# A change to a kernel

A Trainium2 kernel in Tile. Each change is traced through the code before it is run; then its result is given, and at the end why.

## The inputs

From the reference program:

~~~python
D_MODEL = 1024
BATCH = 1
SEQ = 1024
DEPTH = 2
CHUNK = 64
N_A_LAYERS = max(1, DEPTH // 2)
N_B_LAYERS = DEPTH - N_A_LAYERS
A_HEADS = 16
A_HEAD_DIM = D_MODEL // A_HEADS
A_LEFT_CHUNKS = 8
A_BAND = (A_LEFT_CHUNKS + 1) * CHUNK
A_MAX_REL = 2 * CHUNK
B_HEADS = 16
B_NOPE_DIM = 64
B_ROPE_DIM = 32
B_V_DIM = 64
B_Q_LORA = 384
B_KV_LORA = 256
ROPE_THETA = 10000.0
Q_BLOCK = 128
FFN_DIM = 2816
CONV_WIDTH = 3
NORM_EPS = 1e-6
NEG_INF = -1e30
kernel_name = "yoco_chunkrel_mla_convffn_adaln"
_drawn_inputs = setup_inputs
def setup_inputs(seed: int = 0) -> dict:
    key = jax.random.key(seed)
    ks = iter(jax.random.split(key, 40))
    D = D_MODEL
    def nrm(shape, scale):
        return jax.random.normal(next(ks), shape, jnp.float32) * scale
    def gain(shape):
        return 1.0 + nrm(shape, 0.02)
    x = nrm((BATCH, SEQ, D), 1.0)
    c = nrm((BATCH, D), 1.0)
    positions = (jnp.arange(SEQ, dtype=jnp.int32)[None, :]
                 + jax.random.randint(next(ks), (BATCH, 1), 0, 4096, dtype=jnp.int32))
    return {
        "x": x,
        "c": c,
        "positions": positions,
        "mod_w": nrm((DEPTH, D, 6 * D), 0.5 * D ** -0.5),
        "mod_b": nrm((DEPTH, 6 * D), 0.02),
        "norm1_g": gain((DEPTH, D)),
        "norm2_g": gain((DEPTH, D)),
        "a_wqkv": nrm((N_A_LAYERS, D, 3 * A_HEADS * A_HEAD_DIM), D ** -0.5),
        "a_wo": nrm((N_A_LAYERS, A_HEADS * A_HEAD_DIM, D), (A_HEADS * A_HEAD_DIM) ** -0.5),
        "a_rel_bias": nrm((N_A_LAYERS, A_HEADS, 2 * A_MAX_REL + 1), 0.5),
        "kv_mod_w": nrm((D, 2 * D), 0.5 * D ** -0.5),
        "kv_mod_b": nrm((2 * D,), 0.02),
        "kv_norm_g": gain((D,)),
        "b_wdkv": nrm((D, B_KV_LORA), D ** -0.5),
        "b_kv_lat_norm_g": gain((B_KV_LORA,)),
        "b_wuk": nrm((B_KV_LORA, B_HEADS * B_NOPE_DIM), B_KV_LORA ** -0.5),
        "b_wuv": nrm((B_KV_LORA, B_HEADS * B_V_DIM), B_KV_LORA ** -0.5),
        "b_wkr": nrm((D, B_ROPE_DIM), D ** -0.5),
        "b_wdq": nrm((N_B_LAYERS, D, B_Q_LORA), D ** -0.5),
        "b_q_norm_g": gain((N_B_LAYERS, B_Q_LORA)),
        "b_wuq": nrm((N_B_LAYERS, B_Q_LORA, B_HEADS * B_NOPE_DIM), B_Q_LORA ** -0.5),
        "b_wqr": nrm((N_B_LAYERS, B_Q_LORA, B_HEADS * B_ROPE_DIM), B_Q_LORA ** -0.5),
        "b_wo": nrm((N_B_LAYERS, B_HEADS * B_V_DIM, D), (B_HEADS * B_V_DIM) ** -0.5),
        "f_win": nrm((DEPTH, D, 2 * FFN_DIM), D ** -0.5),
        "f_conv_w": nrm((DEPTH, CONV_WIDTH, 2 * FFN_DIM), CONV_WIDTH ** -0.5),
        "f_conv_b": nrm((DEPTH, 2 * FFN_DIM), 0.02),
        "f_wout": nrm((DEPTH, FFN_DIM, D), FFN_DIM ** -0.5),
        "final_g": gain((D,)),
    }
def setup_inputs(seed=0):
    import zlib
    import numpy as np
    out = dict(_drawn_inputs(seed))
    spreads = {}
    factors = {'norm1_g': 8.0,
     'norm2_g': 6.308,
     'a_rel_bias': 3.32,
     'kv_mod_b': 8.0,
     'kv_norm_g': 8.0,
     'b_kv_lat_norm_g': 34.917,
     'b_wkr': 3.607,
     'b_q_norm_g': 8.0,
     'b_wqr': 3.593,
     'f_conv_b': 6.956,
     'final_g': 9.873}
    for name, (base, spread) in spreads.items():
        noise = np.random.default_rng([zlib.crc32(name.encode()), seed]).standard_normal(out[name].shape)
        drawn = base * np.exp(spread * noise) if base else spread * noise
        out[name] = __import__('jax').numpy.asarray(drawn.astype(out[name].dtype))
    for name, factor in factors.items():
        out[name] = (out[name] * factor).astype(out[name].dtype)
    return out
~~~

## The kernel

This version passes the check below. Parts that the changes do not touch are left out, as marked.

~~~python
import math
from contextlib import ExitStack
import numpy as np
import concourse.bass as bass
import concourse.tile as tile
from concourse import mybir
from concourse.masks import make_identity
from concourse._compat import with_exitstack
F32 = mybir.dt.float32
F32R = mybir.dt.float32r
I32 = mybir.dt.int32
AF = mybir.ActivationFunctionType
ALU = mybir.AluOpType
PSUM = bass.MemoryType.PSUM
DRAM = bass.MemoryType.DRAM
P = 128
D = 1024
S = 1024
KT = D // P
HF = 512
NF = 22
EPS = 1e-6
NEG = -1e30
SH1, SC1, G1, SH2, SC2, G2 = range(6)
LEAD = 12
class Fill:
    def __init__(self):
        self.q, self.credit = [], 0.0
    def add(self, gens, due=0):
        self.q += [(g, due) for g in gens]
    def step(self):
        while self.q:
            try:
                next(self.q[0][0])
                return True
            except StopIteration:
                self.q.pop(0)
        return False
    def pull(self, n):
        self.credit += n
        while self.credit >= 1:
            self.credit -= 1
            if not self.step():
                self.credit = 0.0
    def until(self, u):
        while any(d <= u for _, d in self.q):
            if not self.step():
                break
            self.credit -= 1
# ... lines 50 to 57 left out
):
    nc = tc.nc
    V, A, G, T = nc.vector, nc.scalar, nc.gpsimd, nc.tensor
    load = nc.sync.dma_start
    ctx.enter_context(tc.manual_schedule(engines={mybir.EngineType.PE}))
    def pool(name, bufs=1, **kw):
        return tc.tile_pool(name=name, bufs=bufs, reuse_waits="tile", **kw)
    def halves(hf):
        return slice(hf * HF, (hf + 1) * HF)
    cp = ctx.enter_context(pool("cp"))
    hp_ = ctx.enter_context(pool("hnp"))
    dp = ctx.enter_context(tc.tile_pool(name="dp", bufs=1, space=DRAM))
    h0_d = dp.tile([KT, P, S], F32, name="h0_d")
    o_d = [dp.tile([2, KT, P, S], F32, name=f"o_d{l}") for l in range(2)]
    ident = cp.tile([P, P], F32, name="ident")
    make_identity(nc, ident)
    ones = cp.tile([P, P], F32, name="ones")
    G.memset(ones, 1.0)
    def vec(name, src, shape):
        t = cp.tile(shape, F32, name=name)
        load(t, src)
        return t
# ... lines 80 to 82 left out
    cact = cp.tile([P, KT], F32, name="cact")
    A.activation(cact, c_in, AF.Tanh, scale=0.5)
    V.scalar_tensor_tensor(cact, cact, 1.0, c_in, op0=ALU.add, op1=ALU.mult)
    V.tensor_scalar(cact, cact, 0.5, None, op0=ALU.mult)
    mods = cp.tile([P, 112], F32, name="mods")
    def mod(l, j):
        return mods[:, l * 48 + j * 8 : l * 48 + j * 8 + 8]
    def matvec(mp, stage, srcs, per, tag, nacc):
        acc = mp.tile([P, 512], F32, tag=tag, name="macc", bufs=nacc)
        for i, src in enumerate(srcs):
            t = mp.tile([P, per, 512], F32, tag=tag + "w", name="mw", bufs=stage)
            load(t, src)
            for j in range(per):
                kt = i * per + j
                if kt == 0:
                    V.tensor_scalar(acc, t[:, j], cact[:, 0:1], None, op0=ALU.mult)
                else:
                    V.scalar_tensor_tensor(acc, t[:, j], cact[:, kt : kt + 1], acc, op0=ALU.mult, op1=ALU.add)
        return acc
    def columns(ps, acc):
        for i in range(4):
            T.matmul(ps[:, i : i + 1], acc[:, i * P : (i + 1) * P], ones[:, 0:1], start=True, stop=True)
    def mod_rest(mp, psf, ch, nacc=1):
        acc = matvec(mp, 4 - nacc, [mod_r[ch, :, k : k + 1, :] for k in range(KT)], 1, "mr", nacc)
        def finish():
            ps = psf()
            columns(ps, acc)
            m0 = 16 + 4 * ch
            V.tensor_tensor(mods[:, m0 : m0 + 4], ps[:, 0:4], mb[:, m0 : m0 + 4], op=ALU.add)
        return finish
    def gain(name, g, sc):
        t = cp.tile([P, KT], F32, name=name)
        V.scalar_tensor_tensor(t, sc, 1.0, g, op0=ALU.add, op1=ALU.mult)
        return t
    def move(dst, src):
        load(dst.bitcast(F32), src.bitcast(F32))
    def loader(st_pool, w_pool, width, nst, nw, tag="w"):
        def go(src, n):
            st = st_pool.tile([P, width], F32, tag="wst", name="wst", bufs=nst)
            load(st[:, :n], src)
            h = w_pool.tile([P, width], F32R, tag=tag + "H", name="wH", bufs=nw)
            lo = w_pool.tile([P, width], F32R, tag=tag + "L", name="wL", bufs=nw)
            A.copy(h[:, :n], st[:, :n])
            G.tensor_tensor(lo[:, :n], st[:, :n], h[:, :n].bitcast(F32), op=ALU.subtract)
            return h, lo
        return go
    def gemm_k(ps, w, aH, aL, k, nk):
        for i, (lhs, rhs) in enumerate(((w[0], aH), (w[0], aL), (w[1], aH))):
            T.matmul(ps, lhs[:, k * P : (k + 1) * P], rhs(k), start=k == 0 and i == 0, stop=k == nk - 1 and i == 2)
    def gemm(ps, w, a, nk=KT, hook={}):
        for k in range(nk):
            gemm_k(ps, w, a[0], a[1], k, nk)
            if k in hook:
                hook[k]()
    def gemm_gen(psf, wf, a, nk, post):
        w = wf()
        ps = psf()
        for k in range(nk):
            gemm_k(ps, w, a[0], a[1], k, nk)
            if k == nk - 1:
                post(ps)
            yield
    def split(h, lo, src, eh, el):
        if eh is A:
            A.copy(h, src)
        else:
            eh.tensor_copy(h, src)
        el.tensor_tensor(lo, src, h.bitcast(F32), op=ALU.subtract)
    def tmp512(np_):
        return np_.tile([P, HF], F32, tag="nt", name="nt", bufs=4)
    def square_into(np_, acc, src, first):
        if first:
            A.activation(acc, src, AF.Square)
        else:
            sq = tmp512(np_)
            A.activation(sq, src, AF.Square)
            V.tensor_tensor(acc, acc, sq, op=ALU.add)
    def refine(r, v, t):
        V.tensor_tensor(t, r, r, op=ALU.mult)
        V.tensor_tensor(t, t, v, op=ALU.mult)
        V.tensor_scalar(t, t, -0.5, 1.5, op0=ALU.mult, op1=ALU.add)
        V.tensor_tensor(r, r, t, op=ALU.mult)
    def rstd_of(np_, psf, acc, dim):
        ps = psf()
        for n in range(4):
            T.matmul(ps[:, n : n + 1], acc[:, n * P : (n + 1) * P], ones[:, 0:1], start=True, stop=True)
        v, r, t = (np_.tile([P, 4], F32, tag=f"n4{z}", name="n4", bufs=1) for z in "vrt")
# ... lines 170 to 176 left out
        def spread():
            ps = psf()
            for n in range(4):
                ns = slice(n * P, (n + 1) * P)
                T.matmul(ps[:, ns], ones, dg[:, ns], start=True, stop=True)
            A.copy(acc, ps)
        return spread
    def rstd_col(pl, ss):
        V.tensor_scalar(ss, ss, 1.0 / D, EPS, op0=ALU.mult, op1=ALU.add)
        rs = pl.tile([P, 1], F32, tag="rs", name="rs", bufs=2)
        rt = pl.tile([P, 1], F32, tag="rt", name="rt", bufs=2)
        A.activation(rt, ss, AF.Sqrt)
        V.reciprocal(rs, rt)
        refine(rs, ss, rt)
        return rs
    def hn_tiles(hf):
        return (
            hp_.tile([P, KT, HF], F32R, tag=f"hnH{hf}", name=f"hnH{hf}"),
            hp_.tile([P, KT, HF], F32R, tag=f"hnL{hf}", name=f"hnL{hf}"),
        )
    def modulate(np_, h, hf, rstd, gv, sh):
        tH, tL = hn_tiles(hf)
        for k in range(KT):
            t1 = tmp512(np_)
            V.tensor_tensor(t1, h[hf][k], rstd, op=ALU.mult)
            t2 = tmp512(np_)
            A.activation(t2, t1, AF.Identity, bias=sh[:, k : k + 1], scale=gv[:, k : k + 1])
            split(tH[:, k], tL[:, k], t2, A if k % 4 else V, G if k % 4 else V)
        return tH, tL
    def act(hn_):
        return (lambda k: hn_[0][:, k, :], lambda k: hn_[1][:, k, :])
    def scores(ap, pss, npP, i, k0, score, in1, scale, cneg):
        n = P * (i + 1 - k0)
        sp = 1 if n <= HF else 2
        w = n // sp
        pt = ap.tile([P, n], F32, tag="p", name="p", bufs=npP)
        m = ap.tile([P, 2], F32, tag="m", name="m", bufs=4)
        for z in range(sp):
            s = pss.tile([P, HF], F32, tag="s", name="s")
            score(s[:, :w], i, k0 * P + z * w, w)
            V.tensor_tensor_reduce(
                out=pt[:, z * w : (z + 1) * w], in0=s[:, :w], in1=in1(n, z, sp, w),
                scale=1.0, scalar=-3e38, op0=ALU.add, op1=ALU.max, accum_out=m[:, z : z + 1],
            )
        nm = ap.tile([P, 1], F32, tag="nm", name="nm", bufs=4)
        if sp == 1:
            V.tensor_scalar(nm, m[:, 0:1], -scale, None, op0=ALU.mult)
        else:
            V.scalar_tensor_tensor(nm, m[:, 0:1], m[:, 1:2], cneg, op0=ALU.max, op1=ALU.mult)
        l = ap.tile([P, 1], F32, tag="l", name="l", bufs=4)
        A.activation(pt, pt, AF.Exp, bias=nm, scale=scale, accum_out=l)
        rl = ap.tile([P, 1], F32, tag="rl", name="rl", bufs=4)
        V.reciprocal(rl, l)
        G.tensor_scalar(pt, pt, rl, 1.0, op0=ALU.mult, op1=ALU.mult)
        return pt, k0
    def slot_groups(j, kt_lo):
        i0, i1 = 2 * j, 2 * j + 1
        both = list(range(kt_lo(i1), i0 + 1))
        single = [(k, 0) for k in range(kt_lo(i0), kt_lo(i1))] + [(i1, 1)]
        groups = [[(k, b) for k in both[g : g + 2] for b in range(2)] for g in range(0, len(both), 2)]
        if len(groups[-1]) == 2 and len(single) <= 2:
            groups[-1] += single
        else:
            groups.append(single)
        return groups
    def attention(units, ap, pss, pst, pso, npP, npT, kt_lo, env, scale, skew, fill, rate, before, begin, done, lead=0):
        cneg = ap.tile([P, 1], F32, tag="cneg", name="cneg")
        G.memset(cneg, -scale)
        pts, queue, pos = {}, [], {}
        def emit_s(u, b):
            if u < len(units):
                score, in1, _ = env(units[u])
                i = 2 * units[u][1] + b
                pts.setdefault(u, [None, None])[b] = scores(ap, pss, npP, i, kt_lo(i), score, in1, scale, cneg)
        def emit_t(u, gr):
            pT = pst.tile([P, HF], F32, tag="t", name="pT")
            for q, (k, b) in enumerate(gr):
                pt, k0 = pts[u][b]
                T.transpose(pT[:, q * P : (q + 1) * P], pt[:, (k - k0) * P : (k - k0 + 1) * P], ident)
            w = len(gr) * P
            tt = ap.tile([P, 2, HF], F32R, tag="pT", name="pTs", bufs=npT)
            A.copy(tt[:, 0, :w], pT[:, :w])
            V.tensor_tensor(tt[:, 1, :w], pT[:, :w], tt[:, 0, :w].bitcast(F32), op=ALU.subtract)
            return tt
        def emit_v(u, gr, tt, first, last):
            if first:
                pos[u] = pso.tile([P, HF], F32, tag="o", name="po")
            po = pos[u]
            vst = env(units[u])[2]
            mms, q = [], 0
            while q < len(gr):
                k, b = gr[q]
                nq = 2 if q + 1 < len(gr) and gr[q + 1][0] == k else 1
                mms += [(k, b, nq, q, z) for z in range(2)]
                q += nq
            for n, (k, b, nq, q, z) in enumerate(mms):
                T.matmul(
                    po[:, b * P : (b + nq) * P], vst(k), tt[:, z, q * P : (q + nq) * P],
                    start=first and n == 0, stop=last and n == len(mms) - 1, skip_group_check=True,
                )
            if last:
                tmp = ap.tile([P, 256], F32, tag="otmp", name="otmp", bufs=1)
                A.copy(tmp[0:64, :], po[64:128, 0:256])
                done(units[u], lambda dst: V.tensor_tensor(dst, po[0:64, 0:256], tmp[0:64, :], op=ALU.add))
                del pts[u]
        before(0)
        begin(0)
        fill.pull(lead)
        emit_s(0, 0)
        emit_s(0, 1)
        for u in range(len(units)):
            groups = slot_groups(units[u][1], kt_lo)
            r = rate(u)
            for gi, gr in enumerate(groups):
                if gi == 0:
                    if u + 1 < len(units):
                        fill.until(u + 1)
                        before(u + 1)
                    emit_s(u + 1, 0)
                if gi == min(1, len(groups) - 1):
                    emit_s(u + 1, 1)
                tt = emit_t(u, gr)
                fill.pull(r / 2)
                queue.append((u, gr, tt, gi == 0, gi == len(groups) - 1))
                if len(queue) > skew:
                    emit_v(*queue.pop(0))
                if gi == 0 and u:
                    begin(u)
                fill.pull(r / 2)
        while queue:
            emit_v(*queue.pop(0))
            fill.pull(1)
    def store_o(ap, l, pair, j, oF, rows):
        oh = ap.tile([P, 256], F32R, tag="oh", name="oh", bufs=1)
        ol = ap.tile([P, 256], F32R, tag="ol", name="ol", bufs=1)
        split(oh[rows], ol[rows], oF[rows], V, G)
        ts = slice(j * 256, (j + 1) * 256)
        move(o_d[l][0, pair, rows, ts], oh[rows])
        move(o_d[l][1, pair, rows, ts], ol[rows])
# ... lines 316 to 319 left out
    pp = pro.enter_context(pool("pro"))
    psp = pro.enter_context(pool("psp", space=PSUM))
    xts, pend_x = [], []
    for i in range(S // P):
        xt = pp.tile([P, D], F32, tag=f"xt{i}", name="xt")
        load(xt, x[i * P : (i + 1) * P, :])
        xts.append(xt)
    for xt in xts:
        sq = pp.tile([P, D], F32, tag="sq", name="sq", bufs=2)
        ss = pp.tile([P, 1], F32, tag="ss", name="ss", bufs=2)
        A.activation(sq, xt, AF.Square)
        s8 = pp.tile([P, 8], F32, tag="s8", name="s8", bufs=2)
        V.tensor_reduce(s8, sq.rearrange("p (a b) -> p a b", a=8), axis=mybir.AxisListType.X, op=ALU.add)
        V.tensor_reduce(ss, s8, axis=mybir.AxisListType.X, op=ALU.add)
        rs = rstd_col(pp, ss)
        V.tensor_scalar(xt, xt, rs, None, op0=ALU.mult)
    hn = [hn_tiles(hf) for hf in range(2)]
    accs = [psp.tile([P, HF], F32, tag=f"a{n}", name="acc") for n in range(6)]
    g1v = cp.tile([P, KT], F32, name="ga1")
    w0 = {}
    def pro_gemm(k):
        for n in range(6):
            which, hf = (1, 2, 0)[n // 2], n % 2
            a = act(hn[hf])
            gemm_k(accs[n], w0[which], a[0], a[1], k, KT)
    for q in range(4):
# ... lines 346 to 352 left out
        ps = psp.tile([P, HF], F32, tag="x", name="psm", bufs=2)
# ... lines 354 to 358 left out
        for k in (2 * q, 2 * q + 1):
            for hf in range(2):
                ps = psp.tile([P, 4, P], F32, tag="x", name="psx", bufs=2)
# ... lines 362 to 371 left out
    pi = pp.tile([P, P], I32, name="pi")
    load(pi, positions)
    rc = pp.tile([P, 1], F32, name="rc")
    load(rc, inv_freq)
    ang = pp.tile([P, P], F32, name="ang")
    V.tensor_copy(ang, pi)
    V.tensor_scalar(ang, ang, rc, None, op0=ALU.mult)
    nn = pp.tile([P, P], F32, name="nn")
    big = 1.5 * 2.0**23
    V.tensor_scalar(nn, ang, 1.0 / (2 * math.pi), None, op0=ALU.mult)
    V.tensor_scalar(nn, nn, big, None, op0=ALU.add)
# ... lines 383 to 389 left out
    hpi = pp.tile([P, 1], F32, name="hpi")
    G.memset(hpi, math.pi / 2)
    tr = pp.tile([P, 3, P], F32, name="tr")
# ... lines 393 to 396 left out
    trig_d = dp.tile([3, 16, S], F32, name="trig_d")
# ... lines 398 to 401 left out
    with ExitStack() as st:
# ... lines 403 to 405 left out
        psg = lambda: psA.tile([P, HF], F32, tag="g", name="pg", bufs=2)
        class Tagged:
            def __init__(self, tag, bufs):
                self.tag, self.bufs = tag, bufs
            def tile(self, shape, dt, tag, name):
                return psA.tile(shape, dt, tag=self.tag, name=name, bufs=self.bufs)
        pss, pst, pso = Tagged("s", 3), Tagged("t", 2), Tagged("o", 1)
        heads, biases, later = {}, {}, []
        def stack(ps, tiles):
            for e in range(2):
                t, t2 = tiles[e]
                r, o = slice(64 * e, 64 * e + 64), slice(64 - 64 * e, 128 - 64 * e)
                A.copy(t[r, :], ps[r, :])
                V.tensor_tensor(t[o, :], ps[r, :], t[r, :].bitcast(F32), op=ALU.subtract)
                if t2 is not None:
                    move(t2[r, :], t[o, :])
                    move(t2[o, :], t[r, :])
        def new_heads(pair):
            ka = [ap.tile([P, S], F32R, tag="KA", name="KA", bufs=4) for _ in range(2)]
            vst = ap.tile([P, KT, 2, P], F32R, tag="vst", name="vst", bufs=2)
            heads[pair] = ([[None, None], [None, None]], [[None, None], [None, None]], ka, vst)
        def take(pair, which, hf, ps):
            qa, qb, ka, vst = heads[pair]
            if which == 0:
                for e in range(2):
                    qa[e][hf] = ap.tile([P, HF], F32R, tag="QA", name="QA", bufs=6)
                    qb[e][hf] = ap.tile([P, HF], F32R, tag="QB", name="QB", bufs=6)
                stack(ps, [(qa[e][hf], qb[e][hf]) for e in range(2)])
            elif which == 1:
                stack(ps, [(ka[e][:, halves(hf)], None) for e in range(2)])
            else:
                vf = ap.tile([P, HF], F32, tag="vf", name="vf", bufs=2)
                A.copy(vf, ps)
                later.append((vf, vst, hf))
        def v_turn():
            while later:
                vf, vst, hf = later.pop(0)
                pT = pst.tile([P, 4, P], F32, tag="t", name="pvT")
                for q in range(4):
                    T.transpose(pT[:, q], vf[:, q * P : (q + 1) * P], ident)
                for e in range(2):
                    hi = vst[:, hf * 4 : hf * 4 + 4, e, 0:64]
                    A.copy(hi, pT[:, :, 64 * e : 64 * e + 64])
                    V.tensor_tensor(
                        vst[:, hf * 4 : hf * 4 + 4, e, 64:128], pT[:, :, 64 * e : 64 * e + 64], hi.bitcast(F32),
                        op=ALU.subtract,
                    )
        def pair_gens(pair):
            ws = {}
            def wf(which):
                if which not in ws:
                    ws[which] = load_w(wqkv[8 * which + pair], 1024)
                return ws[which]
            def one(which, hf):
                if which == 1 and hf == 0:
                    new_heads(pair)
                for i, _ in enumerate(
                    gemm_gen(psg, lambda: wf(which), act(hn[hf]), KT, lambda ps: take(pair, which, hf, ps))
                ):
                    if i == 3:
                        v_turn()
                    yield
            return [one(w, hf) for hf in range(2) for w in (1, 0, 2)]
        def kt_lo(i):
            return max(0, i - 4)
        def load_bias(pair):
            biases[pair] = []
            for e in range(2):
                bt = ap.tile([P, 640], F32, tag="bias", name="bias", bufs=2)
                load(bt, rel[2 * pair + e])
                G.tensor_scalar(bt, bt, 8.0, 1.0, op0=ALU.mult, op1=ALU.mult)
                G.memset(bt[64:128, 0:64], NEG)
                G.memset(bt[0:64, 576:640], NEG)
                biases[pair].append(bt)
        def env(unit):
            pair, j, e = unit
            qa, qb, ka, vst = heads[pair]
            bias = biases[pair][e]
            def score(dst, i, c0, w):
                hf, qi = divmod(i, 4)
                qs, ks = slice(qi * P, (qi + 1) * P), slice(c0, c0 + w)
                T.matmul(dst, qa[e][hf][:, qs], ka[e][:, ks], start=True, stop=False)
                T.matmul(dst, qb[e][hf][:, qs], ka[e][:, ks], start=False, stop=True)
            def in1(n, z, sp, w):
                return bias[:, 640 - n + z * w : 640 - n + (z + 1) * w]
            return score, in1, lambda k: vst[:, k, e, :]
        oFs, fill, mfin = {}, Fill(), []
        def before(u):
            pair, j, e = units[u]
            if j == 0 and e == 0:
                load_bias(pair)
            if u and j % 2 == 0 and e == 0:
                v_turn()
        def begin(u):
            pair, j, e = units[u]
            if j == 0 and e == 0:
                if pair < 7:
                    gens = pair_gens(pair + 1)
                    fill.add(gens[:3], 8 * pair + 8)
                    fill.add(gens[3:], 8 * pair + 12)
                if mfin:
                    mfin.pop()()
                mfin.append(mod_rest(mp, psg, pair))
        def done(unit, add):
            pair, j, e = unit
            if e == 0:
                oFs[j] = ap.tile([P, 256], F32, tag="oF", name="oF", bufs=2)
            add(oFs[j][64 * e : 64 * e + 64, :])
            if e == 1:
                store_o(ap, 0, pair, j, oFs[j], slice(0, P))
        new_heads(0)
        for n in (0, 4, 2, 1, 5, 3):
            take(0, (1, 2, 0)[n // 2], n % 2, accs[n])
        units = [(pair, j, e) for pair in range(8) for j in range(4) for e in range(2)]
        attention(units, ap, pss, pst, pso, 4, 5, kt_lo, env, 0.125, 2, fill, lambda u: 2.5, before, begin, done, LEAD)
        mfin.pop()()
    def new_h(pl):
        return [[pl.tile([P, HF], F32, tag=f"h{hf}_{m}", name=f"h{hf}_{m}") for m in range(KT)] for hf in range(2)]
    def mix_tail(hT, l, wo, init, np_):
        hn = [None, None]
        with ExitStack() as st:
            sp = st.enter_context(pool(f"wo{l}"))
            psw = st.enter_context(pool(f"psw{l}", space=PSUM))
            psg = lambda: psw.tile([P, HF], F32, tag="g", name="pwo", bufs=3)
            init(sp, psw)
            o = []
            for hf in range(2):
                tH, tL = hn_tiles(hf)
                for k in range(KT):
                    move(tH[:, k], o_d[l][0, k, :, halves(hf)])
                    move(tL[:, k], o_d[l][1, k, :, halves(hf)])
                o.append((tH, tL))
            gv = gain(f"gm{l}", ng[:, 2 + l], mod(l, SC2))
            acc = [np_.tile([P, HF], F32, tag=f"acc{hf}", name="acc") for hf in range(2)]
            lw = loader(wp, sp, 1024, 2, 5, "wo")
            ws = {}
            def norm(hf, psf):
                spread = rstd_of(np_, psf, acc[hf], D)
                def rest():
                    spread()
                    hn[hf] = modulate(np_, hT, hf, acc[hf], gv, mod(l, SH2))
                return rest
            order = [(m, hf) for b in (0, 4) for hf in range(2) for m in range(b, b + 4)]
            for n, (m, hf) in enumerate(order):
                if m not in ws:
                    ws[m] = lw(wo[m], 1024)
                ps = psg()
                gemm(ps, ws[m], act(o[hf]))
                V.scalar_tensor_tensor(hT[hf][m], ps, mod(l, G1)[:, m : m + 1], hT[hf][m], op0=ALU.mult, op1=ALU.add)
                square_into(np_, acc[hf], hT[hf][m], m == 0)
                if n == 12:
                    rest = norm(0, psg)
                if n == 13:
                    rest()
            return hn, lambda psf: norm(1, psf)
    def ffn(hT, l, hn, norm1, fp, psf, extra, tail):
        cw = fp.tile([P, 3, 44], F32, name="cw")
        load(cw, conv_w[:, l])
        cb = fp.tile([P, 44], F32, name="cb")
        load(cb, conv_b[:, l])
        psg = lambda: psf.tile([P, HF], F32, tag="g", name="pg", bufs=2)
# ... lines 567 to 589 left out
        def tile_gen(f, z, hf):
            if hf == 0:
                ws[f, z] = load_w(win[l, f, z], 1024)
                us[f, z] = psf.tile([P, 2, HF], F32, tag="s", name="pu", bufs=3)
                ys[f, z] = fp.tile([P, S], F32, tag=f"y{z}", name="y", bufs=1)
                if z == 1:
                    gs[f] = tuple(fp.tile([P, S], F32R, tag="g" + n, name="g" + n, bufs=3) for n in "HL")
# ... lines 597 to 607 left out
        def wout_tile(fs, m, hf):
            ms, ts = slice(m * P, (m + 1) * P), halves(hf)
            ps = psg()
            mms = [(wos[f][i], gs[f][j], ts) for f in fs for i, j in ((0, 0), (0, 1), (1, 0))]
            for i, (lhs, rhs, t) in enumerate(mms):
                T.matmul(ps, lhs[:, ms], rhs[:, t], start=i == 0, stop=i == len(mms) - 1)
            V.scalar_tensor_tensor(hT[hf][m], ps, mod(l, G2)[:, m : m + 1], hT[hf][m], op0=ALU.mult, op1=ALU.add)
# ... lines 615 to 617 left out
        for n, (f, z, hf) in enumerate(order):
# ... lines 619 to 638 left out
        for n, (fs, m, hf) in enumerate(wq):
# ... lines 640 to 642 left out
    qg = vec("qg", q_g, [P, 3])
    n_st = ctx.enter_context(ExitStack())
    hT = new_h(n_st.enter_context(pool("h0")))
    npool = n_st.enter_context(pool("norm0"))
    def init_x(sp, psw):
        for hf in range(2):
            xs = []
            for n in range(4):
                xt = sp.tile([P, D], F32, tag="xr", name="xr", bufs=4)
                load(xt, x[(4 * hf + n) * P : (4 * hf + n + 1) * P, :])
                xs.append(xt)
            for k in range(KT):
                ps = psw.tile([P, 4, P], F32, tag="x", name="psx", bufs=4)
                for n in range(4):
                    T.transpose(ps[:, n], xs[n][:, k * P : (k + 1) * P], ident)
                if k % 2:
                    V.tensor_copy(hT[hf][k], ps.rearrange("p a b -> p (a b)"))
                else:
                    A.copy(hT[hf][k], ps.rearrange("p a b -> p (a b)"))
    hn, norm1 = mix_tail(hT, 0, a_wo, init_x, npool)
    hkv = [None, None]
    acc = [npool.tile([P, HF], F32, tag=f"acc{hf}", name="acc") for hf in range(2)]
# ... lines 665 to 669 left out
        gkv, nxt = [], []
        def norm_kv(hf, psf):
            spread = rstd_of(npool, psf, acc[hf], D)
            def rest():
                spread()
                if not gkv:
                    gkv.append(gain("gkv", ng[:, 4], mods[:, 104:112]))
                hkv[hf] = modulate(npool, hT, hf, acc[hf], gkv[0], mods[:, 96:104])
            return rest
        def tail0(hf, m, n, psg):
            square_into(npool, acc[hf], hT[hf][m], m == 0)
            load(h0_d[m, :, halves(hf)], hT[hf][m])
            if n == 9:
                nxt.append(norm_kv(0, psg))
            if n == 11:
                nxt.pop()()
# ... lines 686 to 689 left out
    cos = bp.tile([P, S], F32, name="cos")
    sin = bp.tile([P, S], F32, name="sin")
# ... lines 692 to 695 left out
    ckH = bp.tile([P, 2, S], F32R, name="ckH")
    ckL = bp.tile([P, 2, S], F32R, name="ckL")
# ... lines 698 to 701 left out
    def rope(pl, src, hf, dH, dL):
        ts = halves(hf)
        raw = pl.tile([P, HF], F32, tag="rraw", name="rraw")
        A.copy(raw, src)
        sh = pl.tile([P, HF], F32, tag="rsh", name="rsh")
        V.stream_shuffle(sh, raw, mask=swap)
        V.tensor_tensor(raw, raw, cos[:, ts], op=ALU.mult)
        V.tensor_tensor(sh, sh, sin[:, ts], op=ALU.mult)
        V.tensor_tensor(raw, raw, sh, op=ALU.add)
        split(dH, dL, raw, V, G)
    vgrp = {}
    def v_gen(g, load_b, psg):
        vt = hp_.tile([P, KT, 4, P], F32R, tag="hnH0" if g % 2 == 0 else "hnL0", name="vt")
# ... lines 715 to 729 left out
    with ExitStack() as st:
        kp = st.enter_context(pool("kv"))
        psk = st.enter_context(pool("psk", space=PSUM))
        psg = lambda: psk.tile([P, HF], F32, tag="g", name="pg", bufs=4)
        psn = lambda: psk.tile([P, HF], F32, tag="n", name="pn", bufs=2)
        def latent(hn_, w, raw, la, first, hook):
            ps = psg()
            gemm(ps, w, act(hn_), KT, hook)
            A.activation(la if first else raw, ps, AF.Square)
            if not first:
                V.tensor_tensor(la, la, raw, op=ALU.add)
            V.tensor_copy(raw, ps)
        def finish(hf, raws, la, gv, dim, dst):
            spread = rstd_of(npool, psn, la, dim)
            def rest():
                spread()
                dH, dL = dst()
                ts = halves(hf)
                for m, raw in enumerate(raws):
                    V.tensor_tensor(raw, raw, la, op=ALU.mult)
                    A.activation(raw, raw, AF.Identity, scale=gv[:, m : m + 1])
                    split(dH[:, m, ts], dL[:, m, ts], raw, V, V)
            return rest
        stash = {}
        def first_of(name, fn):
            return lambda: stash.__setitem__(name, fn())
        def then(name, *more):
            def go():
                stash.pop(name)()
                for f in more:
                    f()
            return go
# ... lines 762 to 764 left out
        def ck_finish(hf):
            return lambda: finish(hf, *ckr[hf], latg, 256, lambda: (ckH, ckL))
        def hn1_make(hf):
            def go():
                hn1[hf] = modulate(npool, hT, hf, acc[hf], gb1, mod(1, SH1))
            return go
# ... lines 771 to 774 left out
        for hf in range(2):
            raws = [kp.tile([P, HF], F32, tag=f"ck{hf}{m}", name="ckraw") for m in range(2)]
            la = kp.tile([P, HF], F32, tag=f"la{hf}", name="la", bufs=1)
# ... lines 778 to 781 left out
            kr = kp.tile([P, HF], F32, tag=f"kr{hf}", name="kr")
# ... lines 783 to 788 left out
        def cq_tiles():
            if not cq:
                cq.append(hp_.tile([P, 4, S], F32R, tag="hnH1", name="cqH"))
                cq.append(hp_.tile([P, 4, S], F32R, tag="hnL1", name="cqL"))
            return cq
        qraw = []
        def cq_finish(hf):
            return lambda: finish(hf, *qraw[hf], qg, 384, cq_tiles)
# ... lines 797 to 800 left out
        for hf in range(2):
            raws = [kp.tile([P, HF], F32, tag=f"cq{hf}{m}", name="cqraw") for m in range(3)]
            la = kp.tile([P, HF], F32, tag=f"la{hf}", name="la", bufs=1)
# ... lines 804 to 808 left out
        def k_rope(hf):
            rope(kp, krr[hf], hf, cqH[:, 3, halves(hf)], cqL[:, 3, halves(hf)])
# ... lines 811 to 814 left out
        for n, _ in enumerate(vg0):
# ... lines 816 to 819 left out
        for _ in vg1:
# ... lines 821 to 823 left out
    wb = b_st.enter_context(pool("wb", side="right"))
    load_b = loader(wb, wb, 512, 2, 3)
    with ExitStack() as st:
        ap = st.enter_context(pool("attB"))
        psB = st.enter_context(pool("psB", space=PSUM))
        psg = lambda: psB.tile([P, HF], F32, tag="g", name="pg", bufs=2)
        class TaggedB:
            def __init__(self, tag, bufs):
                self.tag, self.bufs = tag, bufs
            def tile(self, shape, dt, tag, name):
                return psB.tile(shape, dt, tag=self.tag, name=name, bufs=self.bufs)
        pss, pst, pso = TaggedB("s", 3), TaggedB("t", 2), TaggedB("o", 1)
        mask = ap.tile([P, 576], F32, name="mask")
        G.memset(mask, 0.0)
        G.memset(mask[0:64, 512:576], NEG)
        qrs, heads = {}, {}
        def qr_gen(g):
            w = load_b(wqr[g], 384)
            qrs[g] = [None, None]
            for hf in range(2):
                ts = halves(hf)
                qh = ap.tile([P, HF], F32R, tag=f"qrH{hf}", name="qrH", bufs=1)
                ql = ap.tile([P, HF], F32R, tag=f"qrL{hf}", name="qrL", bufs=1)
                qrs[g][hf] = (qh, ql)
                yield from gemm_gen(
                    psg, lambda: w, (lambda k: cqH[:, k, ts], lambda k: cqL[:, k, ts]), 3,
                    lambda ps: rope(ap, ps, hf, qh, ql),
                )
        def head_gen(pair):
            hs = []
            for e in range(2):
                t = {n: ap.tile([P, S], F32R, tag="t" + n, name="t" + n, bufs=3) for n in ("qH", "qL", "kH", "kL")}
# ... lines 856 to 863 left out
            heads[pair] = hs
            def put(which, hf, ps):
                ts = halves(hf)
                for e in range(2):
                    t = heads[pair][e]
                    r = slice(64 * e, 64 * e + 64)
                    dH, dL = t[which + "H"], t[which + "L"]
                    A.copy(dH[0:64, ts], ps[r, :])
                    V.tensor_tensor(dL[0:64, ts], ps[r, :], dH[0:64, ts].bitcast(F32), op=ALU.subtract)
            for which, src, n, (cH, cL) in (("k", wuk, 2, (ckH, ckL)), ("q", wuq, 3, (cqH, cqL))):
                w = load_b(src[pair], n * P)
                for hf in range(2):
# ... lines 876 to 879 left out
                    )
        def env(unit):
            pair, j, e = unit
            vt, t = vgrp[pair // 2], heads[pair][e]
            def score(dst, i, c0, w):
                qs, ks = slice(i * P, (i + 1) * P), slice(c0, c0 + w)
                for n, (a, b) in enumerate((("qH", "kH"), ("qL", "kH"), ("qH", "kL"))):
                    T.matmul(dst, t[a][0:96, qs], t[b][0:96, ks], start=n == 0, stop=n == 2)
            def in1(n, z, sp, w):
                return mask[:, 576 - w : 576] if z == sp - 1 else mask[:, 0:w]
            return score, in1, lambda k: vt[:, k, 2 * (pair % 2) + e, :]
        fill = Fill()
        def before(u):
            pair, j, e = units[u]
            return
        def begin(u):
            pair, j, e = units[u]
            if j:
                return
            g = pair // 2
            if e == 0:
                if pair % 2 == 0 and 1 <= g + 1 < 4 and g:
                    fill.add([v_gen(g + 1, load_b, psg)], 8 * pair + 16)
                if pair % 2 == 1 and g + 1 < 4:
                    fill.add([qr_gen(g + 1)], 8 * pair + 4)
            elif pair < 7:
                fill.add([head_gen(pair + 1)], 8 * pair + 8)
        def done(unit, add):
            pair, j, e = unit
            oF = ap.tile([P, 256], F32, tag="oF", name="oF", bufs=2)
            rows = slice(64 * e, 64 * e + 64)
            add(oF[rows, :])
            store_o(ap, 1, pair, j, oF, rows)
        for gen in (qr_gen(0), head_gen(0)):
            for _ in gen:
                pass
        units = [(pair, j, e) for pair in range(8) for e in range(2) for j in range(4)]
        attention(units, ap, pss, pst, pso, 4, 4, lambda i: 0, env, 96.0**-0.5, 2, fill, lambda u: 1.1, before, begin, done)
    b_st.close()
    wp = ctx.enter_context(pool("wp2", side="right"))
    load_w = loader(wp, wp, 1024, 2, 3)
    n2 = ctx.enter_context(ExitStack())
    npool = n2.enter_context(pool("norm1"))
    hT = new_h(n2.enter_context(pool("h1")))
    def init_h(sp, psw):
        for hf in range(2):
            for m in range(KT):
                load(hT[hf][m], h0_d[m, :, halves(hf)])
    hn, norm1 = mix_tail(hT, 1, b_wo, init_h, npool)
    with ExitStack() as st:
        fp = st.enter_context(pool("ffn1"))
        psf = st.enter_context(pool("psf1", space=PSUM))
        fg = fp.tile([P, D], F32, name="fg")
        load(fg, final_g)
        def final(hf):
            for q in range(4):
                ps = psf.tile([P, 2, HF], F32, tag="s", name="pfin", bufs=3)
# ... lines 937 to 939 left out
                junk = fp.tile([P, S], F32, tag=f"y{q % 2}", name="junk", bufs=1)
                ss = npool.tile([P, 1], F32, tag="ss", name="ss", bufs=2)
                A.activation(junk, u, AF.Square, accum_out=ss)
                rs = rstd_col(npool, ss)
                ot = fp.tile([P, S], F32, tag="gH" if q % 2 else "gL", name="ot", bufs=3)
# ... lines 945 to 947 left out
        def tail1(hf, m, n, psg):
            if n == 9:
                final(0)
            if n == 15:
                final(1)
        ffn(hT, 1, hn, norm1, fp, psf, [], tail1)
def _layout(i):
    f = np.ascontiguousarray
    def cols(a):
        return f(a.reshape(a.shape[0] // P, P, -1).transpose(1, 0, 2)) if a.ndim == 2 else f(a.reshape(-1, P).T)
    def stat(w, n=P):
        k, m = w.shape
        return f(w.reshape(k // P, P, m // n, n).transpose(2, 1, 0, 3).reshape(m // n, P, k // P * n))
# ... lines 961 to 970 left out
    return {
# ... lines 972 to 985 left out
        "wkr": stat(np.tile(i["b_wkr"], (1, 4)))[0],
# ... lines 987 to 996 left out
        "inv_freq": f(np.tile(inv, 8)[:, None]),
    }
_OUT = ((1, S, D), "float32")
def kernel(**inputs):
# ... lines 1001 to 1004 left out
    for name, a in _layout({k: np.asarray(v) for k, v in inputs.items()}).items():
        a = np.ascontiguousarray(a)
        arrays[f"in_{name}_dram"] = a
        args.append(nc.dram_tensor(f"in_{name}_dram", a.shape, mybir.dt.from_np(a.dtype), kind="ExternalInput").ap())
    o = nc.dram_tensor("out_dram", (S, D), F32, kind="ExternalOutput").ap()
# ... lines 1010 to 1014 left out
~~~

## The check

Each version is built for the chip and then run in the instruction-level simulator with its race detector on. The run must end, and the outputs must be finite and agree with the reference within bounds. A version can fail by a data race, a semaphore race, a deadlock, NaN or inf, wrong values, a read of memory that it has not written, or a refusal by the build. The simulator fills memory that was never written with NaN and refuses most reads of bytes that still belong to an earlier tile. Tile gives a tile its slot at its first write; tiles of one tag take their slots in the order in which the code first writes them, while other ready work may be reordered; a deadlock over slots is found when the kernel is built. The race detector takes semaphore waits and drains, with what follows from them, as order. Queue order serves between TensorE's matmuls and transposes, except in the row-tile case below; on another engine it does not order a compute instruction's write after an earlier compute instruction's read, whatever the distance. It also counts as data races, when nothing orders them, two engines on one PSUM bank and 32-partition quadrant, reads included; two matmuls from different row tiles of one tiling mode into one bank and quadrant; and two Pool instructions in which different Q7 cores both read or both write the same 16 partitions, the cores being counted from each operand's start partition. A wait on an engine's compute instruction covers its earlier compute instructions. Most reads of SBUF or PSUM bytes last written under another tensor's name are refused, padding included.

## Change 1, to the kernel above

~~~diff
--- before.py
+++ after.py
@@ -205,11 +205,12 @@
         return tH, tL
     def act(hn_):
         return (lambda k: hn_[0][:, k, :], lambda k: hn_[1][:, k, :])
-    def scores(ap, pss, npP, i, k0, score, in1, scale, cneg):
+    def scores(ap, pss, npP, npS, i, k0, score, in1, scale, cneg):
         n = P * (i + 1 - k0)
         sp = 1 if n <= HF else 2
         w = n // sp
-        pt = ap.tile([P, n], F32, tag="p", name="p", bufs=npP)
+        small = npS and n <= HF
+        pt = ap.tile([P, n], F32, tag="ps" if small else "p", name="p", bufs=npS if small else npP)
         m = ap.tile([P, 2], F32, tag="m", name="m", bufs=4)
         for z in range(sp):
             s = pss.tile([P, HF], F32, tag="s", name="s")
@@ -239,7 +240,7 @@
         else:
             groups.append(single)
         return groups
-    def attention(units, ap, pss, pst, pso, npP, npT, kt_lo, env, scale, skew, fill, rate, before, begin, done, lead=0):
+    def attention(units, ap, pss, pst, pso, npP, npS, npT, kt_lo, env, scale, skew, fill, rate, before, begin, done, lead=0, reach=4):
         cneg = ap.tile([P, 1], F32, tag="cneg", name="cneg")
         G.memset(cneg, -scale)
         pts, queue, pos = {}, [], {}
@@ -247,7 +248,7 @@
             if u < len(units):
                 score, in1, _ = env(units[u])
                 i = 2 * units[u][1] + b
-                pts.setdefault(u, [None, None])[b] = scores(ap, pss, npP, i, kt_lo(i), score, in1, scale, cneg)
+                pts.setdefault(u, [None, None])[b] = scores(ap, pss, npP, npS, i, kt_lo(i), score, in1, scale, cneg)
         def emit_t(u, gr):
             pT = pst.tile([P, HF], F32, tag="t", name="pT")
             for q, (k, b) in enumerate(gr):
@@ -279,25 +280,41 @@
                 A.copy(tmp[0:64, :], po[64:128, 0:256])
                 done(units[u], lambda dst: V.tensor_tensor(dst, po[0:64, 0:256], tmp[0:64, :], op=ALU.add))
                 del pts[u]
-        before(0)
+        groups = [slot_groups(un[1], kt_lo) for un in units]
+        blocks = [(v, b) for v in range(len(units)) for b in range(2)]
+        live = {True: 0, False: 0}
+        room = {True: npS, False: npP}
+        def is_small(v, b):
+            i = 2 * units[v][1] + b
+            return bool(npS) and i + 1 - kt_lo(i) <= 4
+        def ahead(u, gi):
+            n = 0
+            while blocks:
+                v, b = blocks[0]
+                lead_ = sum(len(groups[t]) for t in range(max(u, 0), v)) - gi
+                sm = is_small(v, b)
+                if v > u and (n >= 1 + (u < 0) or lead_ > reach or live[sm] >= room[sm]):
+                    break
+                if b == 0:
+                    fill.until(v)
+                    before(v)
+                emit_s(v, b)
+                live[sm] += 1
+                blocks.pop(0)
+                n += v > u
         begin(0)
         fill.pull(lead)
-        emit_s(0, 0)
-        emit_s(0, 1)
+        ahead(-1, 0)
         for u in range(len(units)):
-            groups = slot_groups(units[u][1], kt_lo)
             r = rate(u)
-            for gi, gr in enumerate(groups):
-                if gi == 0:
-                    if u + 1 < len(units):
-                        fill.until(u + 1)
-                        before(u + 1)
-                    emit_s(u + 1, 0)
-                if gi == min(1, len(groups) - 1):
-                    emit_s(u + 1, 1)
+            for gi, gr in enumerate(groups[u]):
+                ahead(u, gi)
                 tt = emit_t(u, gr)
+                if gi == len(groups[u]) - 1:
+                    for b in range(2):
+                        live[is_small(u, b)] -= 1
                 fill.pull(r / 2)
-                queue.append((u, gr, tt, gi == 0, gi == len(groups) - 1))
+                queue.append((u, gr, tt, gi == 0, gi == len(groups[u]) - 1))
                 if len(queue) > skew:
                     emit_v(*queue.pop(0))
                 if gi == 0 and u:
@@ -327,10 +344,11 @@
     for xt in xts:
         sq = pp.tile([P, D], F32, tag="sq", name="sq", bufs=2)
         ss = pp.tile([P, 1], F32, tag="ss", name="ss", bufs=2)
-        A.activation(sq, xt, AF.Square)
-        s8 = pp.tile([P, 8], F32, tag="s8", name="s8", bufs=2)
-        V.tensor_reduce(s8, sq.rearrange("p (a b) -> p a b", a=8), axis=mybir.AxisListType.X, op=ALU.add)
-        V.tensor_reduce(ss, s8, axis=mybir.AxisListType.X, op=ALU.add)
+        s4 = pp.tile([P, 4], F32, tag="s4", name="s4", bufs=2)
+        for n in range(4):
+            ns = slice(256 * n, 256 * n + 256)
+            A.activation(sq[:, ns], xt[:, ns], AF.Square, accum_out=s4[:, n : n + 1])
+        V.tensor_reduce(ss, s4, axis=mybir.AxisListType.X, op=ALU.add)
         rs = rstd_col(pp, ss)
         V.tensor_scalar(xt, xt, rs, None, op0=ALU.mult)
     hn = [hn_tiles(hf) for hf in range(2)]
@@ -415,25 +433,31 @@
             for e in range(2):
                 t, t2 = tiles[e]
                 r, o = slice(64 * e, 64 * e + 64), slice(64 - 64 * e, 128 - 64 * e)
-                A.copy(t[r, :], ps[r, :])
-                V.tensor_tensor(t[o, :], ps[r, :], t[r, :].bitcast(F32), op=ALU.subtract)
-                if t2 is not None:
+                if t2 is None:
+                    A.copy(t[r, :], ps[r, :])
+                    V.tensor_tensor(t[o, :], ps[r, :], t[r, :].bitcast(F32), op=ALU.subtract)
+                else:
+                    A.activation(t[r, :], ps[r, :], AF.Copy, scale=0.125)
+                    V.scalar_tensor_tensor(
+                        t[o, :], ps[r, :], 0.125, t[r, :].bitcast(F32), op0=ALU.mult, op1=ALU.subtract
+                    )
                     move(t2[r, :], t[o, :])
                     move(t2[o, :], t[r, :])
         def new_heads(pair):
             ka = [ap.tile([P, S], F32R, tag="KA", name="KA", bufs=4) for _ in range(2)]
-            vst = ap.tile([P, KT, 2, P], F32R, tag="vst", name="vst", bufs=2)
-            heads[pair] = ([[None, None], [None, None]], [[None, None], [None, None]], ka, vst)
+            heads[pair] = [[[None, None], [None, None]], [[None, None], [None, None]], ka, None]
         def take(pair, which, hf, ps):
             qa, qb, ka, vst = heads[pair]
             if which == 0:
                 for e in range(2):
-                    qa[e][hf] = ap.tile([P, HF], F32R, tag="QA", name="QA", bufs=6)
-                    qb[e][hf] = ap.tile([P, HF], F32R, tag="QB", name="QB", bufs=6)
+                    qa[e][hf] = ap.tile([P, HF], F32R, tag="QA", name="QA", bufs=5)
+                    qb[e][hf] = ap.tile([P, HF], F32R, tag="QB", name="QB", bufs=5)
                 stack(ps, [(qa[e][hf], qb[e][hf]) for e in range(2)])
             elif which == 1:
                 stack(ps, [(ka[e][:, halves(hf)], None) for e in range(2)])
             else:
+                if hf == 0:
+                    vst = heads[pair][3] = ap.tile([P, KT, 2, P], F32R, tag="vst", name="vst", bufs=2)
                 vf = ap.tile([P, HF], F32, tag="vf", name="vf", bufs=2)
                 A.copy(vf, ps)
                 later.append((vf, vst, hf))
@@ -457,7 +481,7 @@
                     ws[which] = load_w(wqkv[8 * which + pair], 1024)
                 return ws[which]
             def one(which, hf):
-                if which == 1 and hf == 0:
+                if which == 2 and hf == 0:
                     new_heads(pair)
                 for i, _ in enumerate(
                     gemm_gen(psg, lambda: wf(which), act(hn[hf]), KT, lambda ps: take(pair, which, hf, ps))
@@ -465,22 +489,19 @@
                     if i == 3:
                         v_turn()
                     yield
-            return [one(w, hf) for hf in range(2) for w in (1, 0, 2)]
+            return [one(w, hf) for hf in range(2) for w in (2, 1, 0)]
         def kt_lo(i):
             return max(0, i - 4)
-        def load_bias(pair):
-            biases[pair] = []
-            for e in range(2):
-                bt = ap.tile([P, 640], F32, tag="bias", name="bias", bufs=2)
-                load(bt, rel[2 * pair + e])
-                G.tensor_scalar(bt, bt, 8.0, 1.0, op0=ALU.mult, op1=ALU.mult)
-                G.memset(bt[64:128, 0:64], NEG)
-                G.memset(bt[0:64, 576:640], NEG)
-                biases[pair].append(bt)
+        def load_bias(pair, e):
+            bt = ap.tile([P, 640], F32, tag="bias", name="bias", bufs=2)
+            load(bt, rel[2 * pair + e])
+            G.memset(bt[64:128, 0:64], NEG)
+            G.memset(bt[0:64, 576:640], NEG)
+            biases[pair, e] = bt
         def env(unit):
             pair, j, e = unit
             qa, qb, ka, vst = heads[pair]
-            bias = biases[pair][e]
+            bias = biases[pair, e]
             def score(dst, i, c0, w):
                 hf, qi = divmod(i, 4)
                 qs, ks = slice(qi * P, (qi + 1) * P), slice(c0, c0 + w)
@@ -492,8 +513,6 @@
         oFs, fill, mfin = {}, Fill(), []
         def before(u):
             pair, j, e = units[u]
-            if j == 0 and e == 0:
-                load_bias(pair)
             if u and j % 2 == 0 and e == 0:
                 v_turn()
         def begin(u):
@@ -506,6 +525,8 @@
                 if mfin:
                     mfin.pop()()
                 mfin.append(mod_rest(mp, psg, pair))
+            if j == 3 and pair < 7:
+                load_bias(pair + 1, e)
         def done(unit, add):
             pair, j, e = unit
             if e == 0:
@@ -513,14 +534,16 @@
             add(oFs[j][64 * e : 64 * e + 64, :])
             if e == 1:
                 store_o(ap, 0, pair, j, oFs[j], slice(0, P))
+        load_bias(0, 0)
+        load_bias(0, 1)
         new_heads(0)
         for n in (0, 4, 2, 1, 5, 3):
             take(0, (1, 2, 0)[n // 2], n % 2, accs[n])
         units = [(pair, j, e) for pair in range(8) for j in range(4) for e in range(2)]
-        attention(units, ap, pss, pst, pso, 4, 5, kt_lo, env, 0.125, 2, fill, lambda u: 2.5, before, begin, done, LEAD)
+        attention(units, ap, pss, pst, pso, 4, 4, 4, kt_lo, env, 1.0, 2, fill, lambda u: 2.5, before, begin, done, LEAD)
         mfin.pop()()
     def new_h(pl):
-        return [[pl.tile([P, HF], F32, tag=f"h{hf}_{m}", name=f"h{hf}_{m}") for m in range(KT)] for hf in range(2)]
+        return [[pl.tile([P, HF], F32, tag=f"h{hf}_{m}", name=f"h{hf}_{m}") for m in range(KT)] for hf in (0, 1)]
     def mix_tail(hT, l, wo, init, np_):
         hn = [None, None]
         with ExitStack() as st:
@@ -642,19 +665,26 @@
     latg = vec("latg", lat_g, [P, 2])
     qg = vec("qg", q_g, [P, 3])
     n_st = ctx.enter_context(ExitStack())
-    hT = new_h(n_st.enter_context(pool("h0")))
+    hp0 = n_st.enter_context(pool("h0"))
+    xs0 = [[hp0.tile([P, HF], F32, tag=f"h1_{2 * n + z}", name="xs") for z in range(2)] for n in range(4)]
+    for n in range(4):
+        for z in range(2):
+            load(xs0[n][z], x[n * P : (n + 1) * P, halves(z)])
+    hT = [[hp0.tile([P, HF], F32, tag=f"h0_{m}", name=f"h0_{m}") for m in range(KT)], None]
     npool = n_st.enter_context(pool("norm0"))
     def init_x(sp, psw):
-        for hf in range(2):
-            xs = []
-            for n in range(4):
-                xt = sp.tile([P, D], F32, tag="xr", name="xr", bufs=4)
-                load(xt, x[(4 * hf + n) * P : (4 * hf + n + 1) * P, :])
-                xs.append(xt)
+        xs1 = []
+        for n in range(4):
+            xt = sp.tile([P, D], F32, tag="xr", name="xr", bufs=4)
+            load(xt, x[(4 + n) * P : (5 + n) * P, :])
+            xs1.append([xt[:, halves(z)] for z in range(2)])
+        for hf, xs in enumerate((xs0, xs1)):
+            if hf:
+                hT[1] = [hp0.tile([P, HF], F32, tag=f"h1_{m}", name=f"h1_{m}") for m in range(KT)]
             for k in range(KT):
                 ps = psw.tile([P, 4, P], F32, tag="x", name="psx", bufs=4)
                 for n in range(4):
-                    T.transpose(ps[:, n], xs[n][:, k * P : (k + 1) * P], ident)
+                    T.transpose(ps[:, n], xs[n][k // 4][:, k % 4 * P : (k % 4 + 1) * P], ident)
                 if k % 2:
                     V.tensor_copy(hT[hf][k], ps.rearrange("p a b -> p (a b)"))
                 else:
@@ -914,7 +944,7 @@
             for _ in gen:
                 pass
         units = [(pair, j, e) for pair in range(8) for e in range(2) for j in range(4)]
-        attention(units, ap, pss, pst, pso, 4, 4, lambda i: 0, env, 96.0**-0.5, 2, fill, lambda u: 1.1, before, begin, done)
+        attention(units, ap, pss, pst, pso, 4, 0, 4, lambda i: 0, env, 96.0**-0.5, 2, fill, lambda u: 1.1, before, begin, done)
     b_st.close()
     wp = ctx.enter_context(pool("wp2", side="right"))
     load_w = loader(wp, wp, 1024, 2, 3)
~~~

### Trace

1. The hunks.
- `scores`: tag "ps" with `npS` slots for n <= 512, otherwise "p".
- `attention`: new `npS` and `reach`; `ahead` with `blocks`, `live` and `room` replaces the fixed one-unit lead.
- Prologue: four ACT accumulations into `s4` replace `s8`.
- `stack`: Q is prescaled by 0.125.
- `new_heads`/`take`: `vst` is created at which 2, hf 0; QA and QB go from 6 slots to 5.
- `pair_gens`: order (2,1,0).
- Bias: one tile per (pair, e), unscaled, loaded at j == 3.
- Layer-A call: npT 5 to 4, scale 1.0. Layer-B call: npS 0.
- `init_x`: the first half of x is loaded early into tags h1_0..h1_7, which `hT[1]` later takes.

2. Space in layer A. "ps" adds 4 x 2048 = 8192 bytes per partition. QA and QB drop one 2048-byte slot each, 4096 in all. "pTs" is 2 x 512 x 4 = 4096 bytes and loses one slot. 8192 - 4096 - 4096 = 0. The h0 pool keeps sixteen 2048-byte tags. The prologue does not grow. No growth.

3. Group counts in layer A with `kt_lo = max(0, i-4)`. j=0: one group of 3. j=1: [4], [2+1], two groups. j=2: 4, 4, then single (0,0),(5,1), three groups, since the last has length 4. j=3: three. A pair has 18 groups, or 45 fill steps at 2.5, against 48 gemm steps. The due values 8p+8 and 8p+12 cover the shortfall.

4. Can `ahead` ask for a bias tile not yet created? At u=8p+6 the pointer: big blocks (6,0),(6,1) are live, gi 0 emits (7,0), gi 1 emits (7,1), and gi 2 reaches (8,0) with lead 3+3-2 = 4 <= 4. It needs `biases[p+1, 0]`, created by `begin(8p+6)` at gi 0. At u=8p+7, gi 0, one block only is allowed by `n >= 1 + (u < 0)`: (8,1), same bias. Then `begin` loads (p+1, 1), and gi 1 emits (9,0). At gi 0 or 1 of unit 6, lead for unit 8 is 6 or 5, which breaks. The keys always exist. For pair 0 both are loaded before `new_heads(0)`.

5. Do the two bias slots collide? (p+1,0) takes the slot of (p,0), last read by unit 8p+6; both its blocks are emitted in `ahead(8p+6, 0)` at the latest, before `begin`. (p+1,1) behaves the same against unit 8p+7. The load therefore waits only on reads already issued. The two memsets cover partitions 64-127 and 0-63, disjoint, so between these two no Q7 cores share partitions.

6. Are the "p"/"ps" slots overrun? `is_small` tests i+1-kt_lo <= 4, the same as n <= 512 in `scores`. Blocks with v > u need live < room. Forced blocks (v <= u) come after earlier units were subtracted, so at most one block is live then. After unit 8p+7: (8,0),(8,1),(9,0),(9,1) make 4 small; at u=8 the block (10,0) breaks on 4 >= 4; at u=9 two are free. At u=10 (10,1) is forced, then (11,0). Release is by transposes already emitted. In layer B `room[True]` is 0 but `is_small` is False, and "p" stays at 2+2 blocks. No wait points forward.

7. First trips. `begin(0)` adds pair 1's generators and `fill.pull(12)` runs them. Generator which 2, hf 0 calls `new_heads(1)`; at i == 3 `v_turn` empties pair 0's two `vf` tiles; at k = 7 `take` makes a third `vf`, whose slot's transpose is already issued. `heads[pair]` is a list, so `heads[pair][3] = ...` works, and hf 1 unpacks that tile. In the initial loop n=2 (which 2, hf 0) precedes n=3. `ahead(-1, 0)` then emits (0,0),(0,1) and stops at n = 2.

8. QA with 5 slots. Pair p holds hf0e0, hf0e1, hf1e0, hf1e1. The next pair's hf0e0 takes the fifth; hf0e1 needs the old hf0e0, last read in unit 8p+2. For pair 0 the write comes at step 24: 12 + 2.5G gives unit 3, after those scores. The next hf1e1 needs the old hf1e0, last read in unit 8p+6. Step 48 falls at G = 14.4, unit 6 at gi 2, whose scores were forced at gi 0. Later pairs have no lead and come later. `until(8p+8)` drains hf 0 only. The question of a cyclic wait is answered no.

9. `vst` is now written earlier: at step 8 after `begin(8p)` at the earliest. It takes the slot of pair p-1, whose last `emit_v` is still queued at `begin(8p)` and pops at unit 8p+1, gi 0, about 3 steps on. Step 8 lies beyond it, so the matmul is already issued. KA of p+1 takes p-1's slots, whose scores are all emitted. hf 1 of V is due by 8p+12 and is turned by then. Four "pTs" slots against at most three in flight suffice.

10. Numerics. Q times 0.125 is exact; the low part is 0.125*ps minus the rounded high part, so the pair sums to q/8. Bias is no longer multiplied by 8 and Exp uses scale 1.0, `cneg` -1: the same logits, maximum included. The scalar-tensor op reads one PSUM tensor and one SBUF tensor, which the Trainium skill's PSUM page allows. The ACTIVATE form func(scale*in+bias) covers Copy with an immediate scale; it also gives an accumulator output. `s4` columns are all written before the reduction; `sq` is never read.

11. Layer B timing. Groups are 1, 2, 3, 4. Live <= 4 holds the lead to unit u+1, and `head_gen(pair+1)` is queued at `begin(8p+4)`, before unit 8p+8 can be reached. `until` precedes `emit_s`, so `heads` and `vgrp` are filled. The omitted parts of `head_gen` are unchanged.

12. `xs0`: x[n rows, half z] sits in h1_{2n+z}; the transpose reads `xs[n][k // 4]` at column (k%4)*128, the same columns. `hT[1]` is created at hf 1, after all hf 0 transposes are issued, so its first writes wait only on earlier reads. `hT` is mutated in place, so `mix_tail` sees the new list.

13. Weighing: no fault was found. The riskiest new access is the score of unit 8p+8 issued at unit 8p+6, gi 2; it is covered by `lead_ > reach`, `fill.until(v)` and the bias load at j == 3. Second is QA's fifth slot, closed by the step counts. The forecast is that the version passes.

Verdict before the run: it passes the check (chance of passing: 83 in 100).

### Result

The version passed the check.

## Why change 1 passed

A near version deadlocked:

~~~text
DeadlockException: Deadlock detected!
Tile tqH_13930 (needed by I-13934, InstDMACopy from kernel.py::118) is waiting for a slot of tag 'tqH' (without tag= or offset=, a tile's tag is its name) of pool 'attB' (bufs=3); all of that tag's slots are held by tqH_13457, tqH_13467, tqH_13920.
Tile tqL_13931 (needed by I-13935, InstDMACopy from kernel.py::118) is waiting for a slot of tag 'tqL' (without tag= or offset=, a tile's tag is its name) of pool 'attB' (bufs=3); all of that tag's slots are held by tqL_13458, tqL_13468, tqL_13921.
[cut]
~~~

From that version to this one:

~~~diff
--- before.py
+++ after.py
@@ -282,18 +282,28 @@
                 del pts[u]
         groups = [slot_groups(un[1], kt_lo) for un in units]
-        nxt, dist = [0], [0]
+        blocks = [(v, b) for v in range(len(units)) for b in range(2)]
+        live = {True: 0, False: 0}
+        room = {True: npS, False: npP}
+        def is_small(v, b):
+            i = 2 * units[v][1] + b
+            return bool(npS) and i + 1 - kt_lo(i) <= 4
         def ahead(u, gi):
-            while nxt[0] < len(units) and dist[0] < 2 * reach:
-                v = nxt[0]
-                if v > u + 2:
+            n = 0
+            while blocks:
+                v, b = blocks[0]
+                lead_ = sum(len(groups[t]) for t in range(max(u, 0), v)) - gi
+                sm = is_small(v, b)
+                if v > u and (n >= 1 + (u < 0) or lead_ > reach or live[sm] >= room[sm]):
                     break
-                fill.until(v)
-                before(v)
-                emit_s(v, 0)
-                emit_s(v, 1)
-                nxt[0] += 1
-                dist[0] += 2 * len(groups[v])
+                if b == 0:
+                    fill.until(v)
+                    before(v)
+                emit_s(v, b)
+                live[sm] += 1
+                blocks.pop(0)
+                n += v > u
         begin(0)
         fill.pull(lead)
+        ahead(-1, 0)
         for u in range(len(units)):
             r = rate(u)
@@ -301,5 +311,7 @@
                 ahead(u, gi)
                 tt = emit_t(u, gr)
-                dist[0] -= 2
+                if gi == len(groups[u]) - 1:
+                    for b in range(2):
+                        live[is_small(u, b)] -= 1
                 fill.pull(r / 2)
                 queue.append((u, gr, tt, gi == 0, gi == len(groups[u]) - 1))
~~~

Layer B could most easily have broken on its four "p" slots. TensorE keeps program order (`manual_schedule`), so a score must not need a slot freed only by a later transpose. The condition `live[sm] >= room[sm]` holds blocks beyond the current unit to the tag's slots, and `live` falls only after the unit's last `emit_t`. The limit `n >= 1 + (u < 0)` spaces them out.

The near version tested `dist[0] < 2 * reach` and `v > u + 2`. In layer B, at unit 0, the distance goes 0, 2, 6 and then 12, so units 0, 1 and 2 are all emitted: six blocks for four slots. Unit 2 has n = 640 and 768, so its scores take four "s" tiles against three slots. Their VectorE reductions need "p" slots that only unit 0's transposes free, and those stand behind the fourth score on TensorE.

The message names `tqH` and `tqL` in `attB`, whose three slots are held. Those waits are likely a consequence: the stalled TensorE still owes reads of the older head tiles. The "p" and "s" waits are not in the printed part.

`reach` alone would not save it: unit 2's lead is 1 + 2 = 3, within 4. The deciding rule, first-write slot order plus TensorE order, comes from the check's text and the code.

The trace in hindsight. Step 6 decided it: it counts live blocks against "p" and "ps" and finds that no wait points forward. Step 11 adds that four live blocks keep layer B's lead at unit u+1. One clause of step 8 is false: unit 8p+6's scores are not forced at gi 0 but are issued during unit 8p+5, at gi 0 and gi 1, as step 4's count of live blocks implies. They come earlier than step 8 says, so its conclusion stands. The conclusions of the other steps hold. The closing step ranks the bias load and QA's fifth slot as the main risks, while the near run shows the "p" count to be the sharper one; step 6 had closed it. The pass settles the open doubts over QA's five slots, the early `vst` write, the two bias slots and the reused h1 tags for this build and simulator only; no chip run is shown. Step 11 leaned on `head_gen`, partly left out.

To carry over. When scores are issued further ahead on an in-order TensorE, count live probability tiles against each tag's slots, and the PSUM tiles of the blocked scores too; a bound on distance in groups does not bound either.
